# A change to a kernel

A Trainium2 kernel in raw Bass. Each change is traced through the code before it is run; then its result is given, and at the end why.

## The inputs

From the reference program:

~~~python
D_MODEL = 1024
BATCH = 1
SEQ = 256
DEPTH = 2
N_BRANCH = 4
HEAD_DIM = 64
BRANCH_WIDTH = D_MODEL // N_BRANCH
N_HEADS = BRANCH_WIDTH // HEAD_DIM
NORM_EPS = 1e-6
RW_DECAY_LORA = 64
RW_AAA_LORA = 64
RW_GATE_LORA = 128
RW_DECAY_SCALE = 0.606531
RW_LN_EPS = 64e-5
SB_BLOCK = 128
RET_CHUNK = 128
RET_GN_EPS = 1e-5
ROPE_BASE = 10000.0
CONV_WIDTH = 31
CONV_LN_EPS = 1e-5
D_FF = 2816
N_EXPERTS = 8
TOP_K = 2
D_FF_EXPERT = 1408
MOE_BLOCK = 256
RW_IN = 3 * BRANCH_WIDTH + RW_DECAY_LORA + RW_AAA_LORA + RW_GATE_LORA
SB_IN = 3 * BRANCH_WIDTH
RET_IN = 4 * BRANCH_WIDTH
CONV_IN = 2 * BRANCH_WIDTH
N_IN = RW_IN + SB_IN + RET_IN + CONV_IN
MIX_SPLITS = [RW_IN, RW_IN + SB_IN, RW_IN + SB_IN + RET_IN]
RW_SPLITS = [BRANCH_WIDTH, 2 * BRANCH_WIDTH, 3 * BRANCH_WIDTH,
             3 * BRANCH_WIDTH + RW_DECAY_LORA, 3 * BRANCH_WIDTH + RW_DECAY_LORA + RW_AAA_LORA]
RMS_EPS = 1e-6
ROPE_THETA = 500000.0
SSD_HEAD_DIM = 64
SSD_D_INNER = D_MODEL
SSD_GROUPS = 4
def setup_inputs(seed=0):
    out = dict(first_inputs(seed))
    for name, value in second_inputs(seed + 1).items():
        if name != "x":
            out[name + "_2"] = value
    return out
def setup_inputs(seed=0):
    import zlib
    import numpy as np
    out = dict(_drawn_inputs(seed))
    spreads = {}
    factors = {'rw_k_k': 3.319,
     'rw_ln_b': 8.0,
     'sb_q_norm': 2.706,
     'conv_b': 6.321,
     'conv_ln_b': 8.0,
     'even_conv_b_2': 6.727,
     'even_q_norm_2': 8.0,
     'even_k_norm_2': 8.0,
     'odd_norm_w_2': 6.285,
     'odd_q_norm_2': 8.0,
     'odd_k_norm_2': 8.0}
    for name, (base, spread) in spreads.items():
        noise = np.random.default_rng([zlib.crc32(name.encode()), seed]).standard_normal(out[name].shape)
        drawn = base * np.exp(spread * noise) if base else spread * noise
        out[name] = jnp.asarray(drawn.astype(out[name].dtype))
    for name, factor in factors.items():
        out[name] = (out[name] * factor).astype(out[name].dtype)
    return out
~~~

## The kernel

This version passes the check below. Parts that the changes do not touch are left out, as marked.

~~~python
import concourse.bass as bass
from concourse import mybir
from contextlib import ExitStack
from collections import namedtuple
import numpy as np
F = mybir.dt.float32
U32 = mybir.dt.uint32
I32 = mybir.dt.int32
R = mybir.dt.float32r
ALU = mybir.AluOpType
ACT = mybir.ActivationFunctionType
AX = mybir.AxisListType
T = 256
# ... lines 14 to 53 left out
    for key, half, width in (("pr", 32, 64), ("pp", 8, 16)):
# ... lines 55 to 70 left out
    put("cp", np.tile(c, (2, 1)))
    put("sp", np.tile(s, (2, 1)))
    put("cpe", np.tile(c[:, PLACE], (2, 1)))
    put("spe", np.tile(s[:, PLACE], (2, 1)))
# ... lines 75 to 127 left out
MUL, ADD, SUB, MAX, MIN = ALU.mult, ALU.add, ALU.subtract, ALU.max, ALU.min
# ... lines 129 to 143 left out
SETS = (2, 2, 2, 1, 1, 1, 1, 1)
GROUPS = ((0,), (1,), (2,), (3, 4), (5, 6), (7,))
CHUNKS = ((0, 512), (512, 512), (1024, 384))
HALVES = (slice(0, 64), slice(64, 128))
def loads(w):
# ... lines 149 to 171 left out
    def up(name, w1, w3, j, nt):
        for k, W in ((1, w1), (3, w3)):
            piece(f"{name}.{k}", j, W[:, 256 * j:min(256 * j + 256, 128 * nt)])
# ... lines 175 to 183 left out
    def expert_up(p, ch):
        c0, width = CHUNKS[ch]
# ... lines 186 to 217 left out
    def up(self, engine, *name):
        self.count[engine] += 1
        if name:
            assert name not in self.table, name
            self.table[name] = engine, self.count[engine]
        return self.sems[engine], 1
    def on(self, *name):
        engine, value = ("PE", 1) if self.known is None else self.known[name]
        return self.sems[engine], value
    def now(self, engine):
        return self.sems[engine], self.count[engine]
class Rehearsal:
    def then_inc(self, sem, n):
        return self
    def wait_ge(self, sem, n):
        return self
# ... lines 234 to 237 left out
def build(nc, w, shapes, cst, par, xT, outT):
    ctx = ExitStack()
    with ctx:
# ... lines 241 to 259 left out
        LOADS, li = loads({k: np.broadcast_to(np.float32(0), n) for k, n in shapes.items()})
# ... lines 261 to 264 left out
        warm, first_half, c0_in, par_in, c1_in, c2_in, lora_in, out_done = (
            sem(k) for k in ("warm_zeros", "first_half_landed", "c0_landed", "par_landed", "c1_landed", "c2_landed", "lora_landed", "out_landed"))
        sems = {"PE": sem("tensor_done"), "V": sem("vector_done"), "A": sem("scalar_done"), "G": sem("gpsimd_done")}
        counts = [Counts(sems)]
        def up(engine, *name):
            return counts[0].up(engine, *name)
        def on(*name):
            return counts[0].on(*name)
        def now(engine):
            return counts[0].now(engine)
# ... lines 275 to 291 left out
        def c(k, p=128, p0=0):
            g, o, n = where[k]
            return CT[g][p0:p0 + p, o:o + n]
        def pc(k, j=0, p0=0, p1=128):
            o, n = poff[k]
            return P_[p0:p1, o + j:o + j + 1]
# ... lines 298 to 303 left out
        ident = c("id")
# ... lines 305 to 312 left out
        def mm(e, out, l, r, start):
            return e.matmul(out, l, r, start=start, stop=True, skip_group_check=True)
# ... lines 315 to 323 left out
        def stt(e, out, a, s, b, o0, o1):
            return e.scalar_tensor_tensor(out=out, in0=a, scalar=s, in1=b, op0=o0, op1=o1)
        def ts(e, out, a, s1, s2, o0, o1=None):
            return e.tensor_scalar(out, a, s1, None, o0) if o1 is None else e.tensor_scalar(out, a, s1, s2, o0, o1)
        def tanh2(e, out, x, bias=0.0):
            return e.activation(out, x, ACT.Tanh, bias=bias, scale=0.5)
        def copy(e, out, x, scale=1.0):
            return e.activation(out, x, ACT.Copy, scale=scale)
        def exp(e, out, x, **k):
            return e.activation(out, x, ACT.Exp, **k)
        def root(e, x, y, a):
            ts(e, y.bitcast(I32), x.bitcast(I32), -0.5, 1595932665.0, MUL, ADD).then_inc(*up("V"))
# ... lines 336 to 338 left out
            e.tensor_tensor(a, a, x, MUL).then_inc(*up("V"))
# ... lines 340 to 344 left out
            e.tensor_tensor(a, a, x, MUL).then_inc(*up("V"))
# ... lines 346 to 349 left out
        def sums(e, cols_, tiles):
# ... lines 351 to 354 left out
        def spread(e, b, rs, js):
            for q, j in enumerate(js):
                for i in range(2):
                    for h in range(2):
                        last = mm(e, b[64 * h:64 * h + 64, T * q + 128 * i:T * q + 128 * i + 128],
                                  rs[:, i, j, h:h + 1].broadcast_to([128, 64]), ident, True)
# ... lines 361 to 384 left out
                round_part(e, i, q)
        def round_part(e, i, q):
            z, to = in_halves(i, q, (parts_of(i)[0], raw_of(i)))
            copy(e, to[0], to[1]).then_inc(*up("A", z % "hi", i))
        def pool_free(e):
            if now("G")[1]:
# ... lines 391 to 397 stand in the diff
            for q in range(2 if i in HALVED else 1):
                rest_part(e, i, q, engine)
        def rest_part(e, i, q, engine):
            hi, lo = parts_of(i)
            z, (l_, r_, h_) = in_halves(i, q, (lo, raw_of(i), hi))
            e.wait_ge(*on(z % "hi", i))
# ... lines 404 to 409 left out
        def rests(e, i):
            for j in range(0 if i == 0 else i + AHEAD, min(i + AHEAD + 1, len(LOADS))):
                if j not in pool_pieces and j not in late_pieces:
                    rest_piece(e, j, "V")
# ... lines 414 to 443 left out
            e.tensor_tensor(SQ[:, 0:2, :], SQ[:, 0:2, :], SQ[:, 2 * j:2 * j + 2, :], ADD).then_inc(*up("V", "joined", n, j))
# ... lines 445 to 461 left out
        def norm_pe(e, n):
# ... lines 463 to 466 left out
            last.then_inc(*up("PE", "norm wide", n))
        def begin_pe(e, n, pieces, between=None):
# ... lines 469 to 490 left out
        def gain_act(e, n, j):
# ... lines 492 to 495 left out
            for k in (2 * j, 2 * j + 1):
                copy(e, H[0][:, k, :], X[:, k, :], scale=pc(NORM_KEY[n], k)).then_inc(*(up("A", "gained hi", n, j) if k % 2 else up("A")))
        def gain_dve(e, n, j):
            e.wait_ge(*on("gained hi", n, j))
            for k in (2 * j, 2 * j + 1):
                stt(e, H[1][:, k, :], X[:, k, :], pc(NORM_KEY[n], k), H[0][:, k, :].bitcast(F), MUL, SUB).then_inc(
                    *(up("V", "gained lo", n, j) if k % 2 else up("V")))
        def wide_act(e, n):
            e.wait_ge(*on("norm wide", n))
            copy(e, WIDE, NORM_BANK[n][:, 0:T]).then_inc(*up("A", "wide", n))
        def widened(e, n, i, out, b):
            e.wait_ge(*on("used", i))
            e.wait_ge(*on("wide", n))
            return e.tensor_tensor(out, two(b), WIDE.unsqueeze(1).broadcast_to([128, 2, T]), MUL)
        def norm_factor(e, n):
            x, r, a = (z[:, 0:2] for z in rt2)
            e.wait_ge(*on("squares", n, 3))
            ts(e, x, NORM_BANK[n][:, 0:129:128], 1.0 / DM, EPS, MUL, ADD).then_inc(*up("V"))
            e.wait_ge(*now("V"))
            root(e, x, r, a).then_inc(*up("V", "norm root", n))
        def norm_dve(e, n, tmp):
            e.wait_ge(*on("wide", n))
            for j in range(8):
                stt(e, tmp[:, j, :], X[:, j, :], pc(NORM_KEY[n], j), WIDE, MUL, MUL).then_inc(*up("V", "normed", n, j))
# ... lines 520 to 522 left out
        def norm_rest(e, n, tmp, k):
            e.wait_ge(*on("H hi", n, k))
            e.tensor_tensor(H[1][:, k:k + 2, :], tmp[:, k:k + 2, :], H[0][:, k:k + 2, :].bitcast(F), SUB).then_inc(*up("V", "H lo", n, k))
# ... lines 526 to 541 left out
        ar = Arena(0)
# ... lines 543 to 545 left out
        own = ar.at
# ... lines 547 to 594 left out
        def bulk_pe(e, l):
            def one(name, j, u):
# ... lines 597 to 601 left out
                column_tile(e, p, bank_of(u), H, 1).then_inc(*up("PE", "used", p))
# ... lines 603 to 718 left out
                e.tensor_tensor(BP[i][1], BV[i], BP[i][0].bitcast(F), SUB).then_inc(*up("V", "branch lo", l, i))
# ... lines 720 to 749 left out
                e.tensor_tensor(Mo, Mo, v, ADD).then_inc(*up("V", "merged", l, n))
# ... lines 751 to 788 left out
        def stick_dve(e, l):
# ... lines 790 to 806 left out
            for h in range(4):
                u, w_ = s_u[h % 2], s_w[h % 2]
# ... lines 809 to 820 left out
        def stick_act(e, l):
# ... lines 822 to 826 left out
            for h in range(4):
                u, w_ = s_u[h % 2], s_w[h % 2]
# ... lines 829 to 906 left out
            e.tensor_tensor(d, y, y, MUL).then_inc(*up("V", "heads squares", *key))
# ... lines 908 to 915 left out
            e.tensor_tensor(y, y, two(b), MUL).then_inc(*up("V"))
# ... lines 917 to 924 left out
            e.tensor_tensor(c_up[:, :, 30:286], acc, d, MUL).then_inc(*up("V"))
# ... lines 926 to 930 left out
                    e.wait_ge(sems["V"], now("V")[1] - 1)
# ... lines 932 to 938 left out
            e.tensor_tensor(d, acc, acc, MUL).then_inc(*up("V", "conv squares", l))
# ... lines 940 to 947 left out
            e.tensor_tensor(acc, acc, b[:, 0:T].unsqueeze(1).broadcast_to([128, 2, T]), MUL).then_inc(*up("V"))
# ... lines 949 to 964 left out
                e.tensor_tensor(s_, r_tm, r_t2, ADD).then_inc(*up("V", "rotated", l, i))
# ... lines 966 to 972 left out
                e.tensor_tensor(u[:, 0:256], b2[:, 0:256], dk, MUL).then_inc(*up("V"))
                e.tensor_tensor(u[:, 256:384], b2[:, 256:384], dk[:, 0:128], MUL).then_inc(*up("V", "ret masked", l, h))
# ... lines 975 to 1189 left out
            e.tensor_tensor(rd[:, 6:8, :], pz[:, 6:8, 0:T], pz[:, 6:8, 1:T + 1], SUB).then_inc(*up("V"))
# ... lines 1191 to 1196 left out
            e.tensor_tensor(rd[:, 0:6, :], pz[:, 0:6, 0:T], pz[:, 0:6, 1:T + 1], SUB).then_inc(*up("V"))
# ... lines 1198 to 1216 left out
            e.tensor_tensor(rtmp, kk, kk, MUL).then_inc(*up("V", "kk squares", l))
            e.wait_ge(*on("Pi", l))
            e.tensor_tensor(cum, cum, sig, SUB).then_inc(*up("V", "decay before", l))
# ... lines 1220 to 1229 left out
            e.tensor_tensor(k, k, rtmp, MUL).then_inc(*up("V"))
# ... lines 1231 to 1233 left out
            e.tensor_tensor(kk, kk, two(b6), MUL).then_inc(*up("V"))
            e.wait_ge(*now("V"))
            e.tensor_tensor(be, kk, aa, MUL).then_inc(*up("V"))
            e.wait_ge(*now("V"))
            e.tensor_tensor(be, be, Pi, MUL).then_inc(*up("V", "beta", l))
            e.tensor_tensor(ka, k, Pi, MUL).then_inc(*up("V", "kappa", l))
# ... lines 1240 to 1244 left out
                e.tensor_tensor(AR[:, i, :, 0, :], ch(kk)[:, i], ch(Pm)[:, i], MUL).then_inc(*up("V"))
                e.tensor_tensor(AR[:, i, :, 1, :], ch(r)[:, i], ch(Pp)[:, i], MUL).then_inc(*up("V", "AR", l, i))
            yield
            e.wait_ge(*on("bonus sums", l))
            e.tensor_tensor(bon, two(b7), v, MUL).then_inc(*up("V", "bon", l))
# ... lines 1250 to 1262 left out
                    e.tensor_copy(Ym8[HALVES[q]], eye).then_inc(*up("V"))
                    e.tensor_copy(Xm[HALVES[q]], eye).then_inc(*(up("V", "eye", l) if q else up("V")))
# ... lines 1265 to 1271 left out
                    e.tensor_tensor(Am, m3(Gm)[:, :, 0:64], msk, MUL).then_inc(*up("V", "level mask", l, lv + 1))
                e.wait_ge(*on("X product", l, lv))
                e.tensor_tensor(Xm, Xm, eight(bx), SUB).then_inc(*up("V"))
                e.wait_ge(*on("Y product", l, lv))
                e.tensor_tensor(Ym8, Ym8, eight(by), SUB).then_inc(*up("V", "Y", l, lv))
# ... lines 1277 to 1283 left out
                    e.tensor_tensor(W, W, b6[hs, 0:256], SUB).then_inc(*up("V", "W", l, q))
# ... lines 1285 to 1290 left out
                        e.tensor_tensor(St, St, ps, ADD).then_inc(*up("V"))
# ... lines 1292 to 1302 left out
            e.tensor_tensor(cum, cum, bon, ADD).then_inc(*up("V"))
            e.wait_ge(*now("V"))
            e.tensor_tensor(cum, cum, gg, MUL).then_inc(*up("V", "branch", l, 0))
# ... lines 1306 to 1315 left out
            e.tensor_tensor(Am, m3(Gm)[:, :, 0:64], msk, MUL).then_inc(*up("G", "level mask", l, 0))
# ... lines 1317 to 1486 left out
        def down_pe(e, name, part, j, nt, first, banks=B[4:8]):
# ... lines 1488 to 1551 left out
            e.tensor_tensor(hid[1][:, 2 * j:2 * j + m, :], v, hid[0][:, 2 * j:2 * j + m, :].bitcast(F), SUB).then_inc(*up("V", "hid lo", name, j))
        def add_X(e, n, j, value, ready):
            e.wait_ge(*ready)
            e.tensor_tensor(X[:, 2 * j:2 * j + 2, :], X[:, 2 * j:2 * j + 2, :], value, ADD).then_inc(*up("V", "added", n, j))
# ... lines 1556 to 1613 left out
        GROUP_OF = {p: g for g, ps in enumerate(GROUPS) for p in ps}
# ... lines 1615 to 1690 left out
            e.tensor_copy(m_lg, B[5][:, 0:16].rearrange("p (i e) -> p i e", i=2)).then_inc(*up("V"))
# ... lines 1692 to 1698 left out
            e.tensor_copy(m_fx, m_idx).then_inc(*up("V"))
# ... lines 1700 to 1704 left out
            e.tensor_tensor(m_sel, m_s1, m_s2, ADD).then_inc(*up("V", "selected"))
            norm_factor(e, 3)
            e.tensor_tensor(m_gs[:, :, 0:1], m_mx[:, :, 1:2], m_mx[:, :, 0:1], SUB).then_inc(*up("V"))
            e.wait_ge(*now("V"))
            e.tensor_tensor(m_gs[:, :, 0:1], m_gs[:, :, 0:1], rt2[1][:, 0:2].unsqueeze(2), MUL).then_inc(*up("V", "logit gap"))
# ... lines 1710 to 1712 left out
            e.tensor_tensor(m_v, B[5][:, 16:32].rearrange("p (i e) -> p i e", i=2), m_sel, MUL).then_inc(*up("V"))
# ... lines 1714 to 1718 left out
            e.tensor_reduce(m_q, m_which, AX.X, ADD).then_inc(*up("V"))
# ... lines 1720 to 1725 left out
            e.tensor_reduce(m_who, m_ids, AX.X, ADD).then_inc(*up("V"))
            e.wait_ge(*now("V"))
            e.tensor_copy(m_int, m_who).then_inc(*up("V", "experts known"))
            by_turn(e, m_v, m_vp)
        def by_turn(e, src, dst):
            wide = m_which.unsqueeze(1).broadcast_to([128, 2, 8, 8])
            e.tensor_tensor(m_prod, src.unsqueeze(2).broadcast_to([128, 2, 8, 8]), wide, MUL).then_inc(*up("V"))
            e.wait_ge(*now("V"))
            e.tensor_reduce(dst, m_prod, AX.X, ADD).then_inc(*up("V"))
# ... lines 1735 to 1741 left out
            e.tensor_tensor(m_gs[:, :, 2:3], m_gs[:, :, 0:1], m_gs[:, :, 1:2], MUL).then_inc(*up("V"))
# ... lines 1743 to 1750 left out
        def places_dve(e, g):
# ... lines 1752 to 1755 left out
            for blk in range(2):
                for n, p in enumerate(GROUPS[g]):
                    w_ = 128 * SETS[p]
# ... lines 1759 to 1820 left out
        def turn_hidden_dve(e, p, ch, s, b):
            m = CHUNKS[ch][1] // 128
            e.wait_ge(*on("hid hi", p, ch, s))
            if (p, s) in PACKED:
                part = m_hid[s][0][:, 4 * ch:4 * ch + m, :]
# ... lines 1826 to 1843 left out
        def expert_up_pe(e, p, ch, k, h):
            i = li["xu", (p, ch, k, h)]
            wv, width, g = wts(i), CHUNKS[ch][1], GROUP_OF[p]
# ... lines 1847 to 1916 left out
        def moe_act(e):
# ... lines 1918 to 1929 left out
            for p in range(9):
                jobs = turn_jobs(p)
                for i in range(18):
                    piece = turn_piece(p, i)
                    if piece is not None:
# ... lines 1935 to 1939 left out
                        if piece[0] == "xu":
                            _, ch, k, h = piece[1]
                            for s in range(SETS[p] if h else 0):
                                t, width = unit[p, ch, s], CHUNKS[ch][1]
# ... lines 1944 to 1959 left out
                        else:
                            n, half, j = piece[1]
                            for s in range(SETS[n] if j == 2 else 0):
                                e.wait_ge(*on(*down_done(n, half, s)))
                                copy(e, m_y[s][0][:, 512 * half:512 * half + 512], down_bank(n, half, s)[:, :]).then_inc(
# ... lines 1965 to 1978 left out
        def packed_dve(e, p, ch, k, s):
            t, width = unit[p, ch, s], CHUNKS[ch][1]
            v = m_vb[t % 2][0:64, 0:width]
            if k == 1:
                e.wait_ge(*on("gate low", t))
                e.tensor_tensor(gate_sum[:, 0:width], B[t % 2][0:64, 0:width], gate_low[:, 0:width], ADD).then_inc(*up("V", "gate sum", t))
                e.wait_ge(*on("half tanh", t))
                e.wait_ge(*on("gate sum", t))
                stt(e, v, v, 1.0, gate_sum[:, 0:width], ADD, MUL).then_inc(*up("V", "gate out", t))
                return
            e.wait_ge(*on("up low", t))
            e.tensor_tensor(up_sum[:, 0:width], B[2 + t % 2][0:64, 0:width], up_low[:, 0:width], ADD).then_inc(*up("V"))
            e.wait_ge(*now("V"))
            e.wait_ge(*on("gate out", t))
            if ch == 0:
                e.wait_ge(*on("PT", p, s))
            stt(e, v, v, m_gh[0:64, 2 * p + s:2 * p + s + 1], up_sum[:, 0:width], MUL, MUL).then_inc(*up("V", "hidden", t))
        def moe_dve(e):
# ... lines 1997 to 2009 left out
            for p in range(9):
# ... lines 2011 to 2013 left out
                for i in range(18):
                    piece = turn_piece(p, i)
                    if piece is not None:
                        if (p, i) != (8, 9):
                            rests(e, li[piece])
                        if piece[0] == "xu":
                            _, ch, k, h = piece[1]
                            for s in range(SETS[p] if h else 0):
                                t, width = unit[p, ch, s], CHUNKS[ch][1]
# ... lines 2023 to 2026 left out
                                if k == 1:
                                    e.wait_ge(*on("half tanh", t))
                                    stt(e, v, v, 1.0, B[t % 2][:, 0:width], ADD, MUL).then_inc(*up("V", "gate out", t))
                                else:
                                    e.wait_ge(*on(*up_done(p, ch, 3, s)))
                                    e.wait_ge(*on("gate out", t))
                                    if ch == 0:
                                        e.wait_ge(*on("PT", p, s))
                                    stt(e, v, v, m_gh[:, 2 * p + s:2 * p + s + 1], B[2 + t % 2][:, 0:width], MUL, MUL).then_inc(*up("V", "hidden", t))
# ... lines 2036 to 2053 left out
        def moe_pool(e):
            for p in range(8):
                for half in range(2):
                    rest_piece(e, li["xd", (p, half, 2)], "G")
        def qk_evac(e, i, u, b, raw, sq, f0, placed):
            rounds(e, i)
            e.wait_ge(*on("used", i))
            for q in range(2):
                dst, src = raw[:, f0 + q, :], two(b)[:, q, :]
                if placed:
                    dst, src = dst.rearrange("p (a m) -> p m a", a=4), src.rearrange("p (m a) -> p m a", a=4)
                copy(e, dst, src).then_inc(*(up("A", "raw", i) if q else up("A")))
            if u >= 2:
                e.wait_ge(*on("head sums", i - 2))
            e.wait_ge(*on("raw", i))
            e.activation(sq[u % 2], raw[:, f0:f0 + 2, :], ACT.Square).then_inc(*up("A", "out", i))
        def qk_sums(e, i, n, f0, sq):
# ... lines 2071 to 2074 left out
            last.then_inc(*up("PE", "head sums", i))
        def qk_factors(e, i, n, name):
            r, x, a = (z[:, 0:4 * n] for z in (rt_[1], rt_[0], rt_[2]))
            e.wait_ge(*on("head sums", i))
            ts(e, x, B[7][:, 0:4 * n], 1.0 / 64, EPS, MUL, ADD).then_inc(*up("V"))
# ... lines 2080 to 2083 left out
            ts(e, rv_[:, :, 0:n // 2, :], rv_[:, :, 0:n // 2, :], -0.125, None, MUL).then_inc(*up("V", "factors", name))
        def turn_pe(e, name, tiles, banks2, tmps, n):
            r = factor_view(rt_, n)
            e.wait_ge(*on("factors", name))
            for s in range(len(tiles) + 1):
                if s:
                    e.wait_ge(*on("unturned", name, s - 1))
                if s < len(tiles) and tiles[s][2]:
# ... lines 2092 to 2137 stand in the diff
                    case = cases[t]
                    for a in case.after:
                        e.wait_ge(*on(*a))
                    if t >= 3:
                        e.wait_ge(*on("attended", name, t - 3))
                    if t >= 2:
                        e.wait_ge(*on("weights by key", name, t - 2, 1))
                    for at, n, qs, keys, _, _ in case.parts:
                        for hh in range(2):
                            last = mm(e, case.banks[hh][:, at:at + n], qs(hh), keys(hh), True)
                    last.then_inc(*up("PE", "scores", name, t))
# ... lines 2149 to 2158 stand in the diff
                    if name == "eo" and t == 2:
                        for z_ in v_in:
                            e.wait_ge(z_, 16 * 8 * 3)
                    if name == "oo" and t == 2:
# ... lines 2163 to 2168 stand in the diff
                    last.then_inc(*up("PE", "values", name, t - 2))
                yield
        def attend_dve(e, name, cases, z):
            for t in range(len(cases) + 2):
                if t < len(cases):
                    case, m = cases[t], z.m[t % 2]
                    e.wait_ge(*on("scores", name, t))
                    for hh in range(2):
                        v = z.v[t % 2][hh]
                        if t >= 2:
                            e.wait_ge(*on("weights turned", name, t - 2, hh))
                        for at, n, _, _, f_, mask in case.parts:
                            stt(e, v[:, at:at + n], case.banks[hh][:, at:at + n], f_(hh), mask, MUL, ADD).then_inc(*up("V"))
                        e.wait_ge(*now("V"))
                        for k, (at, n) in enumerate(case.sums):
                            last = e.tensor_reduce(m[:, 0, hh, k:k + 1], v[:, at:at + n], AX.X, MIN)
# ... lines 2185 to 2196 stand in the diff
                if t < len(cases):
                    m = z.m[t % 2]
                    for hh in range(2):
                        e.wait_ge(*on("weights", name, t, hh))
                        e.reciprocal(m[:, 2, hh, :], m[:, 1, hh, :]).then_inc(*up("V", "one over sum", name, t, hh))
                    yield
        def last_rest(e, name, cases):
            attend_rest(e, name, cases[-1])
            yield
        def attend_rest(e, name, case):
            j, hi, (whole, lo) = case.part
            e.wait_ge(*on("hid hi", name, j))
            e.tensor_tensor(lo, whole, hi.bitcast(F), SUB).then_inc(*up("V", "hid lo", name, j))
        def attend_act(e, name, cases, z):
            for t in range(len(cases) + 2):
                if t < len(cases):
                    case, m = cases[t], z.m[t % 2]
                    for hh in range(2):
                        v = z.v[t % 2][hh]
                        e.wait_ge(*on("top", name, t, hh))
                        for k, (at, n) in enumerate(case.sums):
                            last = exp(e, v[:, at:at + n], v[:, at:at + n], scale=-1.0, bias=m[:, 0, hh, k:k + 1], accum_out=m[:, 1, hh, k:k + 1])
                            last.then_inc(*(up("A", "weights", name, t, hh) if k == len(case.sums) - 1 else up("A")))
                if 1 <= t <= len(cases):
                    n = 128 * len(cases[t - 1].blocks)
                    if t >= 3:
                        e.wait_ge(*on("values", name, t - 3))
                    for hh in range(2):
                        e.wait_ge(*on("weights turned", name, t - 1, hh))
# ... lines 2226 to 2238 stand in the diff
                    copy(e, hi, whole).then_inc(*up("A", "hid hi", name, j))
                yield
        def out_pe(e, name, part, nt, banks):
            for j in range(nt // 2):
                down_pe(e, name, part, j, nt, j == 0, banks)
                yield
# ... lines 2245 to 2260 left out
        xd, cbm = ea(2, 1024), ea(384)
        e_u = [ea(384) for _ in range(2)]
# ... lines 2263 to 2265 left out
        e_tmps = [tuple(ea(T) for _ in range(3)) for _ in range(2)]
# ... lines 2267 to 2271 left out
        e_pad = [pa(2, T + 3) for _ in range(2)]
# ... lines 2273 to 2279 left out
        e_tiles = []
        for hp in range(4):
            e_tiles += [(4 * g + hp, "eqn", False) for g in range(3)] + [(12 + 4 * g + hp, "ekn", True) for g in range(3)]
        e_tmps = [e_tmps[s % 2] for s in range(len(e_tiles))]
# ... lines 2284 to 2286 left out
        def even_case(hp, i):
            own = slice(128 * i, 128 * i + 128)
            def part(g, at, n, ks, mask):
# ... lines 2290 to 2309 left out
        def y_act(e):
            for j in range(4):
                if j == 0:
                    e.wait_ge(*on("turned", "even", 23))
                    e.wait_ge(*on("y normed", 7))
                copy(e, y_hi[:, 2 * j:2 * j + 2, :], xbc[:, 2 * j:2 * j + 2, :]).then_inc(*up("A", "hid hi", "eo", j))
# ... lines 2316 to 2351 left out
        def dil_act(e):
            for u, (name, j) in enumerate(DIL):
                p, b = li[name, j], dil_bank(u)
                if name == "ev":
# ... lines 2356 to 2360 left out
                    copy(e, e_vn[j % 2][:, u % 2, :], b[:, 0:256]).then_inc(*up("A", "out", p, u % 2))
# ... lines 2362 to 2502 left out
        def ssd_dve(e):
# ... lines 2504 to 2549 left out
            for f in range(8):
                g = f // 2
                stt(e, y[:, f, :], y[:, f, :], pc("esn", f), B[1 + g // 2][:, T * (g % 2):T * (g % 2) + T], MUL, MUL).then_inc(*up("V", "y normed", f))
# ... lines 2553 to 2555 left out
        def even_out_pe(e):
            e.wait_ge(*on("attended", "eo", 5))
# ... lines 2558 to 2573 left out
        def even_act(e):
# ... lines 2575 to 2579 left out
            for u in range(14):
                if u < 13:
# ... lines 2582 to 2586 left out
                    if name == "exbc":
                        e.wait_ge(*on("tap pads"))
                        if j >= 2:
                            e.wait_ge(*on("tap sum", j - 2))
                            e.wait_ge(*on("xbc", j - 2))
                        else:
                            e.wait_ge(*on("tap weights"))
                        if j < 3:
                            e.wait_ge(*on("widened", p))
                        else:
                            copy(e, e_pad[j % 2][:, :, 3:T + 3], two(B[u % 8])).then_inc(*up("A"))
# ... lines 2598 to 2602 left out
                    elif name == "edt":
                        copy(e, dtT, B[u % 8][0:16, 0:T]).then_inc(*up("A", "out", p))
# ... lines 2605 to 2610 left out
                if 1 <= u <= 8:
                    j = u - 1
                    e.wait_ge(*on("tap sum", j))
# ... lines 2614 to 2616 left out
        def even_dve(e):
# ... lines 2618 to 2625 left out
            ts(e, cw, pcs("ecw").rearrange("p (a b) -> p a b", a=16), 0.5, None, MUL).then_inc(*up("V"))
            ts(e, cbi, pcs("ecb"), 0.5, None, MUL).then_inc(*up("V", "tap weights"))
# ... lines 2628 to 2631 left out
            for u in range(13):
# ... lines 2633 to 2638 left out
                if name == "exbc":
# ... lines 2640 to 2642 left out
                    for t in range(3):
                        if t:
                            e.wait_ge(*now("V"))
                        for i in range(2):
                            f, acc = 2 * j + i, e_acc[j % 2][:, i, :]
                            last = stt(e, acc, e_pad[j % 2][:, i, t:t + T], cw[:, f, t:t + 1], acc, MUL, ADD)
                            last.then_inc(*(up("V", "tap sum", j) if (t, i) == (2, 1) else up("V")))
                    if j == 0:
                        e.wait_ge(*on("tap sum", 0))
# ... lines 2652 to 2654 left out
                else:
                    e.wait_ge(*on("silu", p))
                    stt(e, zs[:, 2 * j:2 * j + 2, :], e_gt, 1.0, two(B[u % 8]), ADD, MUL).then_inc(*up("V", "out", p))
                    if j == 0:
                        ts(e, dtT, dtT, pc("edt", 0, 0, 16), None, ADD).then_inc(*up("V", "dt biased"))
                    if j == 2:
                        step_sizes_dve(e)
            e.wait_ge(c2_in, 16)
            e.tensor_copy(one_hot, ident[0:16, 0:16]).then_inc(*up("V"))
# ... lines 2664 to 2667 left out
            walk(EVEN, reciprocals=True, bulk=dil_dve(e), D=ssd_dve(e), Q=turn_dve(e, "even", e_tiles, (B[3], B[7]), e_tmps, e_raw),
# ... lines 2669 to 2675 left out
            join_squares(e, 5, 1)
            gain_dve(e, 5, 3)
            join_squares(e, 5, 2)
        def even_pool(e):
            e.wait_ge(*on(*x_done(4, 3)))
            for z in e_pad:
# ... lines 2682 to 2689 stand in the diff
        o_sq = [o_oT[:, 0:2, :], o_oT[:, 2:4, :]]
        o_tmps = [tuple(oa(T) for _ in range(3)) for _ in range(2)]
        o_z = attend_buffers(oa, 384, 2)
        o_gt = oa(2, T)
        o_oThi = oa(8, T, dt=R)
        o_n = o_g
        o_rs = factor_view(rt_, 16)
        o_tiles = []
        for hp in range(8):
            o_tiles += [(hp, "oqn", False), (8 + hp, "okn", True)]
        o_tmps = [o_tmps[s % 2] for s in range(len(o_tiles))]
        def odd_case(hp):
            ca = c("ca")
            def part(i, at, mask):
                return (at, 128 * i + 128, lambda hh: o_raw[HALVES[hh], hp, 128 * i:128 * i + 128],
                        lambda hh: o_raw[HALVES[hh], 8 + hp, 0:128 * i + 128], lambda hh: o_rs[:, i, hp, hh:hh + 1], mask)
# ... lines 2706 to 2708 left out
            after = [("turned", "odd", 2 * hp + 1)]
            if hp == 2:
                after.append(("out", li["ov", 3], 0))
            return Case(after, ((B[0], B[2], B[4])[hp % 3], (B[1], B[3])[hp % 2]),
                        [part(0, 0, ca[:, 128:256]), part(1, 128, ca)], [(0, 128), (128, 256)], [0, 1, 1],
# ... lines 2714 to 2717 left out
        ODDP = [("oqk", j) for j in range(8)] + [("ov", j) for j in range(4) for _ in range(2)] + [("og", j) for j in range(4)]
        ODD = "." * 10 + ".QQ.Q.QQ.AR.QQ.AR...." + "AQRQ." * 5 + "AR." + "AOALOOO"
        assert ODD.count(".") == 26
        def odd_bank(u):
            return B[5] if ODDP[u][0] == "og" else B[6] if u == 2 else B[1] if u == 3 else B[4 + u % 2]
# ... lines 2723 to 2749 left out
        def oddp_act(e):
            for u, (name, j) in enumerate(ODDP[3:], 3):
                p, b = li[name, j], odd_bank(u)
                if name == "ov":
# ... lines 2754 to 2756 left out
                    copy(e, o_v[:, u % 2, 256 * j:256 * j + 256], b[:, 0:256]).then_inc(*up("A", "out", p, u % 2))
# ... lines 2758 to 2783 left out
        def odd_out_pe(e):
            e.wait_ge(*on("attended", "oo", 5))
            for j in (2, 3):
                e.wait_ge(*on("out", li["og", j]))
            yield from out_pe(e, "oo", odd_part, 8, B[4:8])
        def odd_pe(e):
            begin_pe(e, 5, [(li["oqk", 0], B[4]), (li["oqk", 1], B[5]), (li["oqk", 2], B[6])])
            walk(ODD, bulk=oddp_pe(e), Q=turn_pe(e, "odd", o_tiles, (B[6], B[7]), o_tmps, 16),
                 A=attend_pe(e, "oo", o_cases, o_z), O=odd_out_pe(e))
        def odd_act(e):
# ... lines 2794 to 2799 left out
            for j in range(3):
                e.wait_ge(*on("raw", li["oqk", j]))
                if j == 2:
                    e.wait_ge(*on("head sums", li["oqk", 0]))
                e.activation(o_sq[j % 2], o_raw[:, 2 * j:2 * j + 2, :], ACT.Square).then_inc(*up("A", "out", li["oqk", j]))
            walk(ODD, reciprocals=True, bulk=oddp_act(e), A=attend_act(e, "oo", o_cases, o_z), O=out_act(e, "oo", 8))
        def odd_dve(e):
            norm_factor(e, 5)
            rests(e, li["oqk", 0])
            rests(e, li["oqk", 1])
            norm_dve(e, 5, o_n)
            rests(e, li["oqk", 2])
            for j in range(3):
                widened(e, 5, li["oqk", j], o_raw[:, 2 * j:2 * j + 2, :], B[4 + j]).then_inc(*up("V", "raw", li["oqk", j]))
            walk(ODD, reciprocals=True, bulk=oddp_dve(e), Q=turn_dve(e, "odd", o_tiles, (B[6], B[7]), o_tmps, o_raw),
# ... lines 2815 to 2824 stand in the diff
            mix_pe(e, 1)
            moe_pe(e)
            even_pe(e)
            odd_pe(e)
        def vector_program(e):
            mix_dve(e, 0)
# ... lines 2831 to 2838 left out
            mix_act(e, 1)
            moe_act(e)
            even_act(e)
            odd_act(e)
        def gpsimd_program(e):
            mix_pool(e, 0)
# ... lines 2845 to 2851 stand in the diff
            e.wait_ge(*on("out", li["ev", j], 1))
            for a in range(4):
                for h in range(2):
                    p0 = 64 * (a % 2) + 32 * h
                    e.dma_start(e_v[p0:p0 + 32, a // 2, 256 * j:256 * j + 256], e_vn[j % 2][a:128:4, h, :]).then_inc(v_in[j % 2], 16)
        def sync_program(e):
# ... lines 2858 to 2863 left out
            for i, piece in enumerate(LOADS):
                if i == 0:
                    continue
                if piece.turn is not None and piece.turn not in who:
                    e.wait_ge(*on("experts known"))
                    who[piece.turn] = e.value_load(m_int[0:1, piece.turn:piece.turn + 1], min_val=0, max_val=7)
# ... lines 2870 to 2884 left out
                raw = raw_of(i)
# ... lines 2886 to 2889 left out
                e.dma_start(raw, src[:, 0:piece.kt * piece.n]).then_inc(landed[i % RAW], 16)
# ... lines 2891 to 2922 left out
~~~

## The check

Each version is built for the chip and then run in the instruction-level simulator with its race detector on. The run must end, and the outputs must be finite and agree with the reference within bounds. A version can fail by a data race, a semaphore race, a deadlock, NaN or inf, wrong values, a read of memory that it has not written, or a refusal by the build. The simulator fills memory that was never written with NaN and refuses most reads of bytes that still belong to an earlier tile.

## Change 1, to the kernel above

~~~diff
--- before.py
+++ after.py
@@ -391,7 +391,7 @@
                 e.wait_ge(*now("G"))
         odd_late = [li["og", 2], li["og", 3]] + [li["oo.2", j] for j in range(4)]
         even_late = [li["eg", 0], li["eg", 1]] + [li["eo.2", j] for j in range(6)]
-        pool_pieces = {li["xd", (p, half, 2)] for p in range(8) for half in range(2)} | set([] + odd_late)
+        pool_pieces = {li["xd", (p, half, 2)] for p in range(8) for half in range(2)}
         def rest_piece(e, i, engine):
             if engine == "G":
                 pool_free(e)
@@ -2092,46 +2092,36 @@
                     spread(e, banks2[0], r, [tiles[s][0]]).then_inc(*up("PE", "key factors", name, s))
                 if s:
                     if s >= 2:
-                        e.wait_ge(*on("sin part", name, s - 2))
+                        e.wait_ge(*on("turned", name, s - 2))
                     mm(e, banks2[1][:, 0:T], c("pp"), tmps[s - 1][2], True).then_inc(*up("PE", "turn", name, s - 1))
                 yield
         def turn_dve(e, name, tiles, banks2, tmps, raw):
+            cos, sin = {"even": (c("cpe"), c("spe")), "odd": (c("cp"), c("sp"))}[name]
             for s in range(len(tiles) + 1):
                 if s < len(tiles):
                     j, key, is_k = tiles[s]
-                    un = tmps[s][2]
+                    own, un, across = tmps[s]
                     if s >= 2:
-                        e.wait_ge(*on("turn", name, s - 2))
-                        e.wait_ge(*on("cos part", name, s - 2))
+                        e.wait_ge(*on("turned", name, s - 2))
                     if is_k:
                         e.wait_ge(*on("key factors", name, s))
-                        stt(e, un, raw[:, j, :], pc(key), banks2[0][:, 0:T], MUL, MUL).then_inc(*up("V", "unturned", name, s))
+                        stt(e, un, raw[:, j, :], pc(key), banks2[0][:, 0:T], MUL, MUL).then_inc(*up("V"))
+                        e.wait_ge(*now("V"))
+                        e.tensor_tensor(across, un, sin, MUL).then_inc(*up("V", "unturned", name, s))
+                        e.tensor_tensor(own, un, cos, MUL).then_inc(*up("V", "own part", name, s))
                     else:
-                        ts(e, un, raw[:, j, :], pc(key), None, MUL).then_inc(*up("V", "unturned", name, s))
+                        stt(e, across, raw[:, j, :], pc(key), sin, MUL, MUL).then_inc(*up("V", "unturned", name, s))
+                        stt(e, own, raw[:, j, :], pc(key), cos, MUL, MUL).then_inc(*up("V", "own part", name, s))
                 if s:
-                    tmp, tm2, un = tmps[s - 1]
                     e.wait_ge(*on("turn", name, s - 1))
-                    e.tensor_tensor(tm2, banks2[1][:, 0:T], c({"even": "spe", "odd": "sp"}[name]), MUL).then_inc(*up("V", "sin part", name, s - 1))
-                    e.wait_ge(*on("cos part", name, s - 1))
-                    e.wait_ge(*now("V"))
-                    e.tensor_tensor(raw[:, tiles[s - 1][0], :], tmp, tm2, ADD).then_inc(*up("V", "turned", name, s - 1))
-                yield
-        def turn_pool(e, name, tiles, tmps, pieces={}):
-            for s in range(len(tiles) + 1):
-                if s:
-                    tmp, tm2, un = tmps[s - 1]
-                    if s >= 3:
-                        e.wait_ge(*on("turned", name, s - 3))
-                    e.wait_ge(*on("unturned", name, s - 1))
-                    pool_free(e)
-                    e.tensor_tensor(tmp, un, c({"even": "cpe", "odd": "cp"}[name]), MUL).then_inc(*up("G", "cos part", name, s - 1))
-                if s in pieces:
-                    rest_piece(e, pieces[s], "G")
+                    e.wait_ge(*on("own part", name, s - 1))
+                    e.tensor_tensor(raw[:, tiles[s - 1][0], :], banks2[1][:, 0:T], tmps[s - 1][0], ADD).then_inc(*up("V", "turned", name, s - 1))
+                yield
         Case = namedtuple("Case", "after banks parts sums blocks vals out gate part")
-        Buffers = namedtuple("Buffers", "v t d m")
+        Buffers = namedtuple("Buffers", "v t m")
         def attend_buffers(ar, n, groups):
             return Buffers([[ar(n) for _ in range(2)] for _ in range(2)], [[ar(n) for _ in range(2)] for _ in range(2)],
-                           [[[ar(128) for _ in range(groups)] for _ in range(2)] for _ in range(2)], [ar(3, 2, groups) for _ in range(2)])
+                           [ar(3, 2, groups) for _ in range(2)])
         def attend_pe(e, name, cases, z):
             for t in range(len(cases) + 2):
                 if t < len(cases):
@@ -2149,10 +2139,9 @@
                 if 1 <= t <= len(cases):
                     case = cases[t - 1]
                     for hh in range(2):
-                        e.wait_ge(*on("diagonal", name, t - 1, hh))
-                        for j, k in enumerate(case.blocks):
-                            last = mm(e, case.banks[hh][:, 128 * j:128 * j + 128], z.v[(t - 1) % 2][hh][:, 128 * j:128 * j + 128],
-                                      z.d[(t - 1) % 2][hh][k], True)
+                        e.wait_ge(*on("weights", name, t - 1, hh))
+                        for j in range(len(case.blocks)):
+                            last = e.transpose(case.banks[hh][:, 128 * j:128 * j + 128], z.v[(t - 1) % 2][hh][:, 128 * j:128 * j + 128], ident)
                         last.then_inc(*up("PE", "weights turned", name, t - 1, hh))
                 if t >= 2:
                     case = cases[t - 2]
@@ -2163,6 +2152,11 @@
                         e.wait_ge(*on("out", li["ov", 3], 1))
                     for hh in range(2):
                         e.wait_ge(*on("weights by key", name, t - 2, hh))
+                        e.wait_ge(*on("one over sum", name, t - 2, hh))
+                    for k in range(len(case.sums)):
+                        for hh in range(2):
+                            mm(e, case.banks[0][HALVES[hh], 256 + 128 * k:384 + 128 * k],
+                               z.m[t % 2][:, 2, hh, k:k + 1].broadcast_to([128, 64]), ident, True)
                     for n, (val, at, w_, to) in enumerate(case.vals):
                         for hh in range(2):
                             last = mm(e, case.banks[0][HALVES[hh], to:to + w_], val(hh), z.t[t % 2][hh][:, at:at + w_], n == 0)
@@ -2185,12 +2179,15 @@
                             last.then_inc(*(up("V", "top", name, t, hh) if k == len(case.sums) - 1 else up("V")))
                 if t >= 2:
                     case = cases[t - 2]
-                    o = case.banks[0][:, 0:max(to + w_ for _, _, w_, to in case.vals)]
+                    width = 128 * len(case.sums)
+                    o, over = case.banks[0][:, 0:width], case.banks[0][:, 256:256 + width]
+                    if case.gate.shape != o.shape:
+                        o, over = (z_.rearrange("p (a m) -> p a m", a=2) for z_ in (o, over))
+                    e.wait_ge(*on("out", li["og", (t - 2) // 2] if name == "oo" else li["eg", (t - 2) // 4]))
                     e.wait_ge(*on("values", name, t - 2))
-                    if case.gate.shape != o.shape:
-                        o = o.rearrange("p (a m) -> p a m", a=2)
-                    e.wait_ge(*on("out", li["og", (t - 2) // 2] if name == "oo" else li["eg", (t - 2) // 4]))
-                    stt(e, case.out, o, 0.5, case.gate, MUL, MUL).then_inc(*up("V", "attended", name, t - 2))
+                    stt(e, case.gate, over, 0.5, case.gate, MUL, MUL).then_inc(*up("V"))
+                    e.wait_ge(*now("V"))
+                    e.tensor_tensor(case.out, o, case.gate, MUL).then_inc(*up("V", "attended", name, t - 2))
                 if t >= 3 and cases[t - 3].part is not None:
                     attend_rest(e, name, cases[t - 3])
                 yield
@@ -2226,13 +2223,6 @@
                         copy(e, z.t[(t - 1) % 2][hh][:, 0:n], cases[t - 1].banks[hh][:, 0:n]).then_inc(*up("A", "weights by key", name, t - 1, hh))
                 if t < len(cases):
                     yield
-                    for hh in range(2):
-                        e.wait_ge(*on("one over sum", name, t, hh))
-                        if t >= 2:
-                            e.wait_ge(*on("weights turned", name, t - 2, hh))
-                        for k in range(len(cases[t].sums)):
-                            last = copy(e, z.d[t % 2][hh][k], ident, scale=z.m[t % 2][:, 2, hh, k:k + 1])
-                            last.then_inc(*(up("A", "diagonal", name, t, hh) if k == len(cases[t].sums) - 1 else up("A")))
                 if t >= 2 and cases[t - 2].part is not None:
                     j, hi, (whole, _) = cases[t - 2].part
                     e.wait_ge(*on("attended", name, t - 2))
@@ -2682,8 +2672,6 @@
                 pool_free(e)
                 last = e.memset(z[:, :, 0:3], 0.0)
                 last.then_inc(*(up("G", "tap pads") if z is e_pad[1] else up("G")))
-            e.wait_ge(c2_in, 16)
-            turn_pool(e, "even", e_tiles, e_tmps)
         oa = Arena(0)
         o_raw = oa(16, T)
         o_v, o_g, (o_oT, o_oTlo) = oa(2, 1024), oa(8, T), in_place(oa, 8, T)
@@ -2815,10 +2803,6 @@
                  A=attend_dve(e, "oo", o_cases, o_z), L=last_rest(e, "oo", o_cases), O=out_dve(e, "oo", 8))
             for j in range(4):
                 add_X(e, 6, j, two(B[4 + j]), filled("oo", j))
-        def odd_pool(e):
-            turn_pool(e, "odd", o_tiles, o_tmps, {9: odd_late[0], 11: odd_late[1], 15: odd_late[2]})
-            for p in odd_late[3:]:
-                rest_piece(e, p, "G")
         def tensor_program(e):
             mix_pe(e, 0)
             ffn_pe(e)
@@ -2845,7 +2829,6 @@
             mix_pool(e, 1)
             moe_pool(e)
             even_pool(e)
-            odd_pool(e)
         def x_quarter(j):
             return xT[:, 2 * j:2 * j + 2, :]
         def place_values(e, j):
~~~

### Trace

1. Hunks.
- H1: `pool_pieces` drops `odd_late`; those `rest_piece` calls move from G to V through `rests`.
- H2: `turn_pe` waits on "turned" s-2. `turn_dve` computes `own`, `un`, `across` on V, then adds PSUM `banks2[1]`. `turn_pool` is removed. `Buffers` drops `d`.
- H3: `attend_pe` uses `e.transpose` into `case.banks[hh]`, waiting on "weights".
- H4: new matmuls spread `m[:,2]` into `banks[0]` columns 256 upward, waiting on "one over sum".
- H5: `attend_dve` scales `case.gate` in place by `over`, then multiplies by `o`.
- H6: the "diagonal" copies leave `attend_act`.
- H7 to H9: `turn_pool`, `odd_pool` and the `c2_in` wait leave the G program.

2. Rotation values. `own, un, across = tmps[s]`, so `tmps[s-1][2]`, the moving operand of the `pp` matmul, is now `across`. Old: un·cos + (P un)·sin. New: un·cos + P(un·sin). These agree if the sin table is equal on the rows that P pairs. `("pp", 8, 16)` pairs rows 8 apart inside 16. The lines that build `s` and `pp` are left out, so the place of the sign is not shown. With the sign in the matrix and the angles repeated over both halves, the two forms are equal; the printed lines show no fault.

3. Rotation ordering. The tmps alternate by s%2. At step s V overwrites `across` and `own` of parity s after `on("turned", s-2)`. That add came after "turn" s-2, the matmul that read `across`, and itself read `own`. Both readers are done. `un` is read by the two products of step s-2: "turn" s-2 follows "unturned" s-2, and the add waits "own part" s-2. `banks2[1]`: PE at step s writes turn s-1 after "turned" s-2, the last reader of that bank. `banks2[0]`: PE spreads for step s after "unturned" s-1. With s=4 as a key tile after a key tile s=3, the `stt` reading the bank precedes `e.wait_ge(*now("V"))`, which precedes "unturned" 3. The bank read is complete. `raw[:, j]` is read by both products of a query tile, or by the first `stt` of a key tile, then written at step s+1 after "turn" s and "own part" s. No cycle: V step 2 waits "turned" 0, emitted at step 1; PE step 2 waits "turned" 0 and "unturned" 1, both earlier on V.

4. Removed `c2_in` wait on G. It guarded `cpe` for `turn_pool`. `even_dve` has `e.wait_ge(c2_in, 16)` before its `walk`, so V's table reads are covered, in the odd layer as well.

5. H1. `rests` skips j in `pool_pieces` or `late_pieces`. The six `odd_late` pieces now get their rest on V at `rests(e, j - AHEAD)`, unless `late_pieces` holds them. The definition of `late_pieces` and the `rests` calls of `oddp_dve` and `out_dve` are left out. `rest_part` waits on the "hi" rounding by A, as for every other piece. The printed lines show no missing increment.

6. Transpose. Operands are fp32 `v` in SBUF, `ident` in SBUF, output fp32 in PSUM. The Trainium skill, page "PSUM — Partial Sum Buffer", says a transpose writes the input dtype uncast, and its pairing hazard concerns 1- and 2-byte elements; fp32 is a 4-byte write. In the odd case the width is 3×128 = 384 ≤ 512. Does it overwrite scores still being read? "weights" t-1 follows "top", which follows the `now("V")` wait after the `stt` reads of that bank. Does V overwrite `v` early? It waits "weights turned" t-2.

7. New spread matmuls, columns. Odd: `sums` has 2 entries, so k=0 writes 256:384, k=1 writes 384:512, inside the bank. These columns held transposed weights (0:384). PE first waits "weights by key" t-2 for both hh, so A's copies out of the bank are complete. Output `[64 partitions, 128]` = lhsT[128,64].T @ ident gives m[q] in column q on all 64 rows, the same form as `spread`. `m[t%2]` is `m[(t-2)%2]`, correct parity. Sum group k matches query block k, output columns 128k, and `over` matches `o` column by column. Even: `width = 128*len(sums)`; the even case's `sums` and `vals` are left out.

8. Written-bits. The spreads use `start=True` and precede the value matmuls. Value matmul n=0 has `start` for each hh and clears the bits of its two quadrants in the bank, not the data, as the same PSUM page states; the spread values survive. Later value matmuls find their columns clear or accumulate as before. Nothing accumulates in 256:512.

9. Overwrite of `m[:,2]`. PE reads `m[t%2][:,2]` of case t-2 at step t. V writes `m[t%2][:,2]` for case t by `e.reciprocal` at the end of its step t. Is it ordered after PE's read? Earlier in the same step V executes `e.wait_ge(*on("values", name, t - 2))`. "values" is attached to the last value matmul, and the Trainium skill, page "TensorE: Matmul & The Clock Gate", states that matmuls end in program order, so the spreads are finished. For t=2: values 0, then reciprocal of case 2 into m[0]. For t=0,1 there is no earlier reader. The wait closes it.

10. Waits lost with H6. A's waits on "one over sum" t ordered V's read of `m[:,1]` (case t) before A's `accum_out` into `m[:,1]` at case t+2. Is it still ordered? A's exp for t+2 waits "top" t+2. That reduce follows `e.wait_ge(*now("V"))` in step t+2, whose count includes the reciprocals of step t. V's rewrite of `m[:,0]` is ordered too: the reciprocal of step t waited "weights" t. The lost "weights turned" t-2 wait guarded only `d`.

11. Deadlock in attention. PE step t: scores t, transposes t-1, then "one over sum" t-2, which V emits at the end of step t-2 after "weights" t-2. That needs only "top" t-2. V step t waits "values" t-2; PE needs "weights" t-1 (A, after "top" t-1 from V step t-1) and "weights by key" t-2. All point backward. The yield counts of the generators are unchanged.

12. H5. `stt` has one PSUM tensor input (`over`) and SBUF `gate`; the product has `o` in PSUM and `gate` in SBUF: legal. The in-place gate write follows the "out" wait of its piece, and `now("V")` separates it from the read. The indices `(t-2)//2` and `(t-2)//4` suggest one slice per case; the gate slices are left out. Bank reuse: PE's scores t wait "attended" t-3, which follows both reads, and `banks[0]` cycles with period 3 in the odd case. Removing `d` shrinks the arenas and shifts what is allocated after it.

13. Weighing. No printed line shows a fault. The riskiest new access is PE's read of `m[t%2][:,2]` against the next reciprocal, closed by `on("values", name, t - 2)`. Residual risk lies in the unseen sign placement of the sin tables, in `late_pieces`, and in shifted arena overlaps. The forecast is a pass.

Verdict before the run: it passes the check (chance of passing: 66 in 100).

### Result

The version passed the check.

## Why change 1 passed

A near version failed with a data race:

~~~text
PsumBankConflict: PSUM bank conflict (core 0): DVE READ(b0) and the earlier PE WRITE(b0) both use PSUM bank 0, partitions 0-31, and nothing orders them: the earlier instruction is PE instruction #11015 and engine DVE is only synchronized with PE instructions through #11008.
Prior Instruction I-12313 :  PE Matmult out=[dt.float32@b0_set:[[512, 64], [1, 128]]] in=[dt.float32@s_arena_set+4480:[[24072, 128], [1, 128]], dt.float32@s_arena_set+17345:[[24072, 128], [1, 64]]] start_tensor_calc=False stop_tensor_calc=True tile_size=(128, 64) tile_position=(0, 0) 
[cut]
~~~

From that version to this one:

~~~diff
--- before.py
+++ after.py
@@ -2156,7 +2156,6 @@
                     for k in range(len(case.sums)):
                         for hh in range(2):
-                            last = mm(e, case.banks[0][HALVES[hh], 256 + 128 * k:384 + 128 * k],
-                                      z.m[t % 2][:, 2, hh, k:k + 1].broadcast_to([128, 64]), ident, True)
-                    last.then_inc(*up("PE", "sums wide", name, t - 2))
+                            mm(e, case.banks[0][HALVES[hh], 256 + 128 * k:384 + 128 * k],
+                               z.m[t % 2][:, 2, hh, k:k + 1].broadcast_to([128, 64]), ident, True)
                     for n, (val, at, w_, to) in enumerate(case.vals):
                         for hh in range(2):
@@ -2186,7 +2185,6 @@
                         o, over = (z_.rearrange("p (a m) -> p a m", a=2) for z_ in (o, over))
                     e.wait_ge(*on("out", li["og", (t - 2) // 2] if name == "oo" else li["eg", (t - 2) // 4]))
-                    e.wait_ge(*on("sums wide", name, t - 2))
+                    e.wait_ge(*on("values", name, t - 2))
                     stt(e, case.gate, over, 0.5, case.gate, MUL, MUL).then_inc(*up("V"))
-                    e.wait_ge(*on("values", name, t - 2))
                     e.wait_ge(*now("V"))
                     e.tensor_tensor(case.out, o, case.gate, MUL).then_inc(*up("V", "attended", name, t - 2))
~~~

The new spread matmuls put the reciprocals into `case.banks[0][..., 256 + 128 * k:384 + 128 * k]`. The value matmuls then write the lower columns of the same bank. V reads both ranges.

The Trainium skill, page "PSUM — Partial Sum Buffer", gives the rule: two engines on one bank and quadrant at once collide even on disjoint columns, raising an error and mostly giving wrong reads.

The near version let V's `stt` read `over` after only `on("sums wide", name, t - 2)`, while PE went on to the value matmuls. The message shows a DVE read of bank 0, partitions 0-31. It is synchronized with PE through #11008 but not with #11015. That instruction is a matmul with `start_tensor_calc=False` and a dense `[1, 64]` operand, which matches a value matmul with `n > 0`, since the spreads start fresh and use a broadcast operand. The reading instruction is cut from the message; that `stt` is the only DVE read of the bank whose wait on PE differs between the two versions.

This version places `e.wait_ge(*on("values", name, t - 2))` before the `stt`. "values" rides on the last value matmul. Matmuls end in program order, as step 9 noted, so PE has finished with the bank. In the odd case, where `banks[0]` repeats every three cases, the next scores into it wait `on("attended", name, t - 3)`; the banks of the even case are left out.

On a chip. No chip run of this version is shown, and a pass in the simulator leaves that open.

The trace in hindsight. Step 9 named the deciding wait, `on("values", name, t - 2)`, but only for the SBUF overwrite of `m[:,2]`. Steps 12 and 13 never asked whether V's read of `over` could overlap the value matmuls in the same bank, which was the sharpest risk. Step 7 says the spread columns 256:512 held transposed weights; in the odd case the three blocks end at column 384, so only 256:384 did. Steps 2, 5, 7 (even case) and 12 (gate slices) rested on left-out lines. For these inputs in the simulator, the pass settles the sin-table symmetry, the rests of the `odd_late` pieces, the gate slices and the shifted arena overlaps.

To carry over. When a change adds a second result in other columns of a PSUM bank that TensorE keeps writing, check that each VectorE or ScalarE read of that bank waits on the last matmul into the bank and quadrant, not only on the matmul that wrote the columns being read, unless the matmuls after that one wait for the read.
